# Full-height low-part key tiles in the second block's attention, with the third-phase slot pool split into an attention pool and an output pool

A Trainium2 kernel in Tile, reviewed for correctness before it was run.

## The reference

~~~python
import jax, jax.numpy as jnp
from jax import lax
import numpy as np
import math
D_MODEL = 1024
BATCH = 1
SEQ = 512
DEPTH = 1
EPS = 1e-6
CONV_WIDTH = D_MODEL
CONV_K = 3
GDN_HEADS = 8
GDN_DK = 128
GDN_DV = 128
GDN_CONV_K = 4
GDN_CHUNK = 64
GDN_QK = GDN_HEADS * GDN_DK
GDN_VW = GDN_HEADS * GDN_DV
D_FF = 256 * ((8 * D_MODEL // 3 + 255) // 256)
FFN_CONV_K = 3
IN_SPLITS = (CONV_WIDTH, CONV_WIDTH, CONV_WIDTH, GDN_QK, GDN_QK, GDN_VW, GDN_VW, GDN_HEADS, GDN_HEADS, D_MODEL, D_MODEL)
IN_WIDTH = sum(IN_SPLITS)
def _split_points():
    pts, acc = [], 0
    for w in IN_SPLITS[:-1]:
        acc += w
        pts.append(acc)
    return pts
def rmsnorm(x, g):
    xf = x.astype(jnp.float32)
    y = xf * lax.rsqrt(jnp.mean(xf * xf, axis=-1, keepdims=True) + EPS)
    return (y * g.astype(jnp.float32)).astype(x.dtype)
def l2norm(x):
    return x * lax.rsqrt(jnp.sum(x * x, axis=-1, keepdims=True) + EPS)
def causal_dwconv(x, w):
    K = w.shape[0]
    S = x.shape[1]
    xp = jnp.pad(x, ((0, 0), (K - 1, 0), (0, 0)))
    return sum(xp[:, j:j + S] * w[j] for j in range(K))
def short_conv_branch(bg, cg, xv, conv_w):
    return bg * causal_dwconv(cg * xv, conv_w)
def gated_delta_rule_chunked(q, k, v, g, beta):
    Bsz, S, H, dk = q.shape
    dv = v.shape[-1]
    C = GDN_CHUNK
    N = S // C
    def chunks(t):
        return t.reshape(Bsz, N, C, H, *t.shape[3:]).swapaxes(2, 3)
    q, k, v, g, beta = (chunks(t) for t in (q, k, v, g, beta))
    G = jnp.cumsum(g, axis=-1)
    tril = jnp.tril(jnp.ones((C, C), dtype=bool))
    strict = jnp.tril(jnp.ones((C, C), dtype=bool), -1)
    decay = jnp.exp(jnp.where(tril, G[..., :, None] - G[..., None, :], -jnp.inf))
    k_beta = k * beta[..., None]
    v_beta = v * beta[..., None]
    L = jnp.where(strict, jnp.einsum('bnhid,bnhjd->bnhij', k_beta, k) * decay, 0.0)
    eye = jnp.eye(C, dtype=q.dtype)
    rhs = jnp.concatenate([v_beta, k_beta * jnp.exp(G)[..., None]], axis=-1)
    sol = lax.linalg.triangular_solve(eye + L, rhs, left_side=True, lower=True)
    u, w = sol[..., :dv], sol[..., dv:]
    A_qk = jnp.einsum('bnhid,bnhjd->bnhij', q, k) * decay
    q_dec = q * jnp.exp(G)[..., None]
    G_last = G[..., -1:]
    k_dec = k * jnp.exp(G_last - G)[..., None]
    def step(state, inp):
        q_c, k_c, u_c, w_c, A_c, gl = inp
        v_new = u_c - jnp.einsum('bhcd,bhde->bhce', w_c, state)
        o = jnp.einsum('bhcd,bhde->bhce', q_c, state) + jnp.einsum('bhij,bhje->bhie', A_c, v_new)
        state = state * jnp.exp(gl)[..., None] + jnp.einsum('bhcd,bhce->bhde', k_c, v_new)
        return state, o
    xs = tuple(jnp.moveaxis(t, 1, 0) for t in (q_dec, k_dec, u, w, A_qk, G_last))
    state0 = jnp.zeros((Bsz, H, dk, dv), dtype=q.dtype)
    _, o = lax.scan(step, state0, xs)
    return o.transpose(1, 0, 3, 2, 4).reshape(Bsz, S, H, dv)
def gdn_branch(q, k, v, z, a, b, conv_w, A_log, dt_bias, norm_g):
    Bsz, S, _ = q.shape
    dtype = q.dtype
    f32 = jnp.float32
    qkv = jax.nn.silu(causal_dwconv(jnp.concatenate([q, k, v], axis=-1), conv_w))
    q, k, v = jnp.split(qkv, [GDN_QK, 2 * GDN_QK], axis=-1)
    q = l2norm(q.reshape(Bsz, S, GDN_HEADS, GDN_DK).astype(f32)) * (GDN_DK ** -0.5)
    k = l2norm(k.reshape(Bsz, S, GDN_HEADS, GDN_DK).astype(f32))
    v = v.reshape(Bsz, S, GDN_HEADS, GDN_DV).astype(f32)
    beta = jax.nn.sigmoid(b.astype(f32))
    g = -jnp.exp(A_log.astype(f32)) * jax.nn.softplus(a.astype(f32) + dt_bias.astype(f32))
    o = gated_delta_rule_chunked(q, k, v, g, beta)
    o = o * lax.rsqrt(jnp.mean(o * o, axis=-1, keepdims=True) + EPS) * norm_g.astype(f32)
    o = o * jax.nn.silu(z.reshape(Bsz, S, GDN_HEADS, GDN_DV).astype(f32))
    return o.reshape(Bsz, S, GDN_VW).astype(dtype)
def conv_ffn(h, w_up, conv_w, w_down):
    up = causal_dwconv(h @ w_up, conv_w)
    gate, val = jnp.split(up, [D_FF], axis=-1)
    return (jax.nn.silu(gate) * val) @ w_down
def first_inputs(seed: int = 0) -> dict:
    key = jax.random.key(seed)
    ks = jax.random.split(key, 16)
    f32 = jnp.float32
    nrm = lambda k, shape, scale: jax.random.normal(k, shape, f32) * scale
    x = jax.random.normal(ks[0], (BATCH, SEQ, D_MODEL), f32)
    norm_mix_g = 1.0 + nrm(ks[1], (DEPTH, D_MODEL), 0.02)
    w_in = nrm(ks[2], (DEPTH, D_MODEL, IN_WIDTH), D_MODEL ** -0.5)
    conv_a_w = nrm(ks[3], (DEPTH, CONV_K, CONV_WIDTH), CONV_K ** -0.5)
    gdn_conv_w = nrm(ks[4], (DEPTH, GDN_CONV_K, 2 * GDN_QK + GDN_VW), GDN_CONV_K ** -0.5)
    gdn_A_log = jnp.log(jax.random.uniform(ks[5], (DEPTH, GDN_HEADS), f32, 1.0, 16.0))
    dt = jnp.exp(jax.random.uniform(ks[6], (DEPTH, GDN_HEADS), f32, np.log(1e-3), np.log(1e-1)))
    gdn_dt_bias = dt + jnp.log(-jnp.expm1(-dt))
    gdn_norm_g = 1.0 + nrm(ks[7], (DEPTH, GDN_DV), 0.02)
    w_a_out = nrm(ks[8], (DEPTH, CONV_WIDTH, D_MODEL), CONV_WIDTH ** -0.5)
    w_b_out = nrm(ks[9], (DEPTH, GDN_VW, D_MODEL), GDN_VW ** -0.5)
    w_o = nrm(ks[10], (DEPTH, D_MODEL, D_MODEL), D_MODEL ** -0.5)
    norm_ffn_g = 1.0 + nrm(ks[11], (DEPTH, D_MODEL), 0.02)
    w_up = nrm(ks[12], (DEPTH, D_MODEL, 2 * D_FF), D_MODEL ** -0.5)
    ffn_conv_w = nrm(ks[13], (DEPTH, FFN_CONV_K, 2 * D_FF), FFN_CONV_K ** -0.5)
    w_down = nrm(ks[14], (DEPTH, D_FF, D_MODEL), D_FF ** -0.5)
    norm_final_g = 1.0 + nrm(ks[15], (D_MODEL,), 0.02)
    return {"x": x, "norm_mix_g": norm_mix_g, "w_in": w_in, "conv_a_w": conv_a_w,
            "gdn_conv_w": gdn_conv_w, "gdn_A_log": gdn_A_log, "gdn_dt_bias": gdn_dt_bias,
            "gdn_norm_g": gdn_norm_g, "w_a_out": w_a_out, "w_b_out": w_b_out, "w_o": w_o,
            "norm_ffn_g": norm_ffn_g, "w_up": w_up, "ffn_conv_w": ffn_conv_w, "w_down": w_down,
            "norm_final_g": norm_final_g}
def first_block(x, norm_mix_g, w_in, conv_a_w, gdn_conv_w, gdn_A_log, gdn_dt_bias, gdn_norm_g,
              w_a_out, w_b_out, w_o, norm_ffn_g, w_up, ffn_conv_w, w_down, norm_final_g):
    pts = _split_points()
    for l in range(DEPTH):
        h = rmsnorm(x, norm_mix_g[l])
        proj = h @ w_in[l]
        bg, cg, xv, q, k, v, z, a, b, ga, gb = jnp.split(proj, pts, axis=-1)
        y_a = short_conv_branch(bg, cg, xv, conv_a_w[l]) @ w_a_out[l]
        y_b = gdn_branch(q, k, v, z, a, b, gdn_conv_w[l], gdn_A_log[l], gdn_dt_bias[l],
                         gdn_norm_g[l]) @ w_b_out[l]
        mix = jax.nn.sigmoid(ga) * y_a + jax.nn.sigmoid(gb) * y_b
        x = x + mix @ w_o[l]
        h = rmsnorm(x, norm_ffn_g[l])
        x = x + conv_ffn(h, w_up[l], ffn_conv_w[l], w_down[l])
    return rmsnorm(x, norm_final_g)
CHUNK = 64
HEAD_DIM = 64
POOL_WINDOWS = (2, 4, 8, 16)
POOL_WIDTH = D_MODEL // 4
POOL_GROUP = POOL_WIDTH // len(POOL_WINDOWS)
DSA_WIDTH = 3 * D_MODEL // 8
DSA_HEADS = DSA_WIDTH // HEAD_DIM
FOX_WIDTH = 3 * D_MODEL // 8
FOX_HEADS = FOX_WIDTH // HEAD_DIM
MIX_WIDTH = POOL_WIDTH + DSA_WIDTH + FOX_WIDTH
IDX_HEADS = 8
IDX_DIM = 32
DSA_TOPK_MAX = 256
DSA_QBLOCK = 32
FOX_QBLOCK = 128
RMS_EPS = 1e-6
IN_SIZES = (
    POOL_WIDTH, POOL_WIDTH,
    DSA_WIDTH, DSA_WIDTH, DSA_WIDTH, DSA_WIDTH,
    IDX_HEADS * IDX_DIM, IDX_DIM, IDX_HEADS,
    FOX_WIDTH, FOX_WIDTH, FOX_WIDTH, FOX_WIDTH,
    FOX_HEADS,
)
IN_COLS = 2 * POOL_WIDTH + 4 * DSA_WIDTH + IDX_HEADS * IDX_DIM + IDX_DIM + IDX_HEADS + 4 * FOX_WIDTH + FOX_HEADS
def rmsnorm_2(x, g):
    xf = x.astype(jnp.float32)
    y = xf * lax.rsqrt(jnp.mean(xf * xf, axis=-1, keepdims=True) + RMS_EPS)
    return (y * g.astype(jnp.float32)).astype(x.dtype)
def split_columns(z):
    parts = []
    off = 0
    for n in IN_SIZES:
        parts.append(z[..., off:off + n])
        off += n
    return parts
def pool_mixer(v, w_grp, scale):
    B, L, _ = v.shape
    vf = v.astype(jnp.float32)
    cs = jnp.pad(jnp.cumsum(vf, axis=1), ((0, 0), (1, 0), (0, 0)))
    t = jnp.arange(L)
    outs = []
    for gi, w in enumerate(POOL_WINDOWS):
        sl = slice(gi * POOL_GROUP, (gi + 1) * POOL_GROUP)
        c = cs[:, :, sl]
        lo = jnp.maximum(t + 1 - w, 0)
        win_sum = c[:, t + 1] - c[:, lo]
        cnt = (t + 1 - lo).astype(jnp.float32)[None, :, None]
        outs.append(win_sum / cnt - vf[:, :, sl])
    p = jnp.stack(outs, axis=2).astype(v.dtype)
    y = jnp.einsum('blgc,gcd->blgd', p, w_grp).reshape(B, L, POOL_WIDTH)
    return y * scale
def dsa_mixer(q, k, v, iq, ik, iw, topk):
    B, L, H, dh = q.shape
    n_blocks = L // DSA_QBLOCK
    key_pos = jnp.arange(L)
    sm_scale = 1.0 / math.sqrt(dh)
    gather = jax.vmap(lambda arr, idx: arr[idx])
    def block(bi):
        start = bi * DSA_QBLOCK
        qb = lax.dynamic_slice_in_dim(q, start, DSA_QBLOCK, axis=1)
        iqb = lax.dynamic_slice_in_dim(iq, start, DSA_QBLOCK, axis=1)
        iwb = lax.dynamic_slice_in_dim(iw, start, DSA_QBLOCK, axis=1)
        qpos = start + jnp.arange(DSA_QBLOCK)
        limit = (qpos // CHUNK + 1) * CHUNK
        dots = jnp.einsum('bqhd,bsd->bqhs', iqb, ik).astype(jnp.float32)
        score = jnp.einsum('bqh,bqhs->bqs', iwb.astype(jnp.float32), jax.nn.relu(dots))
        admissible = key_pos[None, None, :] < limit[None, :, None]
        score = jnp.where(admissible, score, -jnp.inf)
        _, sel = lax.top_k(score, topk)
        valid = sel < limit[None, :, None]
        kg = gather(k, sel)
        vg = gather(v, sel)
        s = jnp.einsum('bqhd,bqkhd->bqhk', qb, kg).astype(jnp.float32) * sm_scale
        s = jnp.where(valid[:, :, None, :], s, -jnp.inf)
        p = jax.nn.softmax(s, axis=-1).astype(v.dtype)
        return jnp.einsum('bqhk,bqkhd->bqhd', p, vg)
    o = lax.map(block, jnp.arange(n_blocks))
    return jnp.transpose(o, (1, 0, 2, 3, 4)).reshape(B, L, H, dh)
def fox_mixer(q, k, v, log_f):
    B, L, H, dh = q.shape
    sm_scale = 1.0 / math.sqrt(dh)
    F = jnp.transpose(jnp.cumsum(log_f, axis=1), (0, 2, 1))
    outs = []
    for bi in range(L // FOX_QBLOCK):
        s0 = bi * FOX_QBLOCK
        e = s0 + FOX_QBLOCK
        s = jnp.einsum('bqhd,bkhd->bhqk', q[:, s0:e], k[:, :e]).astype(jnp.float32) * sm_scale
        s = s + F[:, :, s0:e, None] - F[:, :, None, :e]
        mask = jnp.arange(s0, e)[:, None] >= jnp.arange(e)[None, :]
        s = jnp.where(mask[None, None], s, -jnp.inf)
        p = jax.nn.softmax(s, axis=-1).astype(v.dtype)
        outs.append(jnp.einsum('bhqk,bkhd->bqhd', p, v[:, :e]))
    return jnp.concatenate(outs, axis=1)
def second_inputs(seed: int = 0) -> dict:
    key = jax.random.key(seed)
    ks = jax.random.split(key, 9)
    x = jax.random.normal(ks[0], (BATCH, SEQ, D_MODEL), jnp.float32)
    w_in = jax.random.normal(ks[1], (DEPTH, D_MODEL, IN_COLS), jnp.float32) * D_MODEL ** -0.5
    norm_g = 1.0 + 0.02 * jax.random.normal(ks[2], (DEPTH, D_MODEL), jnp.float32)
    pool_w = jax.random.normal(ks[3], (DEPTH, len(POOL_WINDOWS), POOL_GROUP, POOL_GROUP), jnp.float32) * POOL_GROUP ** -0.5
    pool_scale = 1.0 + 0.1 * jax.random.normal(ks[4], (DEPTH, POOL_WIDTH), jnp.float32)
    fox_bf = 3.0 + 0.5 * jax.random.normal(ks[5], (DEPTH, FOX_HEADS), jnp.float32)
    w_out = jax.random.normal(ks[6], (DEPTH, MIX_WIDTH, D_MODEL), jnp.float32) * MIX_WIDTH ** -0.5
    final_g = 1.0 + 0.02 * jax.random.normal(ks[7], (D_MODEL,), jnp.float32)
    return {'x': x, 'w_in': w_in, 'norm_g': norm_g, 'pool_w': pool_w, 'pool_scale': pool_scale,
            'fox_bf': fox_bf, 'w_out': w_out, 'final_g': final_g}
def second_block(x, w_in, norm_g, pool_w, pool_scale, fox_bf, w_out, final_g):
    B, L, _ = x.shape
    topk = min(DSA_TOPK_MAX, L // 4)
    idx_w_scale = IDX_HEADS ** -0.5
    for layer in range(DEPTH):
        h = rmsnorm_2(x, norm_g[layer])
        z = jnp.einsum('bld,dc->blc', h, w_in[layer])
        (pv, pg, dq, dk, dv, dg, iq, ik, iw, fq, fk, fv, fg, ff) = split_columns(z)
        a_out = pool_mixer(pv, pool_w[layer], pool_scale[layer]) * jax.nn.silu(pg)
        b_o = dsa_mixer(dq.reshape(B, L, DSA_HEADS, HEAD_DIM), dk.reshape(B, L, DSA_HEADS, HEAD_DIM),
                        dv.reshape(B, L, DSA_HEADS, HEAD_DIM), iq.reshape(B, L, IDX_HEADS, IDX_DIM),
                        ik, iw * idx_w_scale, topk)
        b_out = b_o.reshape(B, L, DSA_WIDTH) * jax.nn.silu(dg)
        log_f = jax.nn.log_sigmoid(ff.astype(jnp.float32) + fox_bf[layer].astype(jnp.float32))
        c_o = fox_mixer(fq.reshape(B, L, FOX_HEADS, HEAD_DIM), fk.reshape(B, L, FOX_HEADS, HEAD_DIM),
                        fv.reshape(B, L, FOX_HEADS, HEAD_DIM), log_f)
        c_out = c_o.reshape(B, L, FOX_WIDTH) * jax.nn.silu(fg)
        mixed = jnp.concatenate([a_out, b_out, c_out], axis=-1)
        x = x + jnp.einsum('blc,cd->bld', mixed, w_out[layer])
    return rmsnorm_2(x, final_g)
def setup_inputs(seed=0):
    out = dict(first_inputs(seed))
    for name, value in second_inputs(seed + 1).items():
        if name != "x":
            out[name + "_2"] = value
    return out
def reference(
    x, norm_mix_g, w_in, conv_a_w, gdn_conv_w, gdn_A_log, gdn_dt_bias, gdn_norm_g, w_a_out,
    w_b_out, w_o, norm_ffn_g, w_up, ffn_conv_w, w_down, norm_final_g, w_in_2, norm_g_2,
    pool_w_2, pool_scale_2, fox_bf_2, w_out_2, final_g_2,
):
    x = first_block(
        x, norm_mix_g, w_in, conv_a_w, gdn_conv_w, gdn_A_log, gdn_dt_bias, gdn_norm_g, w_a_out,
        w_b_out, w_o, norm_ffn_g, w_up, ffn_conv_w, w_down, norm_final_g,
    )
    return second_block(
        x, w_in_2, norm_g_2, pool_w_2, pool_scale_2, fox_bf_2, w_out_2, final_g_2,
    )
_drawn_inputs = setup_inputs
def setup_inputs(seed=0):
    import zlib
    import numpy as np
    out = dict(_drawn_inputs(seed))
    spreads = {}
    factors = {'gdn_norm_g': 7.622, 'norm_ffn_g': 3.721, 'norm_g_2': 5.373, 'final_g_2': 2.808}
    for name, (base, spread) in spreads.items():
        noise = np.random.default_rng([zlib.crc32(name.encode()), seed]).standard_normal(out[name].shape)
        drawn = base * np.exp(spread * noise) if base else spread * noise
        out[name] = __import__('jax').numpy.asarray(drawn.astype(out[name].dtype))
    for name, factor in factors.items():
        out[name] = (out[name] * factor).astype(out[name].dtype)
    return out
~~~

## The kernel before

This version passed the check below.

Parts that the change does not touch are left out, as marked.

~~~python
from contextlib import ExitStack
import numpy as np
import concourse.bass as bass
import concourse.tile as tile
from concourse import mybir
F32 = mybir.dt.float32
R32 = mybir.dt.float32r
AF = mybir.ActivationFunctionType
OP = mybir.AluOpType
PSUM = bass.MemoryType.PSUM
DRAM = bass.MemoryType.DRAM
S = 512
D = 1024
KD = D // 128
HEADS = 8
FF = 2816
NF = FF // 128
EPS = 1e-6
BIG = 1e30
IN1 = dict(bg=0, cg=1024, xv=2048, q=3072, k=4096, v=5120, z=6144, a=7168, b=7176, ga=7184, gb=8208)
IN2 = dict(pv=(0, 2), pg=(256, 2), dq=(512, 3), dk=(896, 3), dv=(1280, 3), dg=(1664, 3), iq=(2048, 2),
           fq=(2344, 3), fk=(2728, 3), fv=(3112, 3), fg=(3496, 3))
KOUT = [5, 6, 7, 2, 3, 0, 1, 4]
NATT = 3
NPOOL = 20
LPOOL = 4
RES = 6
AHEAD_P, AHEAD_V = 1000, 600
FIRST = [("xv", 0), ("ab", 0), ("xv", 1), ("xv", 2), ("xv", 3)]
NPRE = 5
ZLAG = 1
CONVS = (3, 3, 4, 4, 3, 4, 2, 3)
# ... lines 33 to 37 left out
PCOLS = {}
# ... lines 39 to 43 left out
NPCOL = _n
class Clock:
    SMALL = ("tiny", "hsm", "GT", "fin")
# ... lines 47 to 137 left out
class Slots:
# ... lines 139 to 141 left out
    def get(self, some=None):
# ... lines 143 to 145 left out
        t = pool.tile([128, S], self.dt, name=tag, tag=tag, bufs=1)
# ... lines 147 to 150 left out
class Weights:
    PIECE = 4
# ... lines 153 to 160 left out
    def load(self, n, between=None):
        while self.n_dma < min(n, len(self.items)):
            ap, nk = self.items[self.n_dma]
            t = self.pool.tile([128, 8, 128], F32, name="w_raw", bufs=3)
# ... lines 165 to 172 left out
    def upto(self, n):
        _, act, vec, gps = self.e
        while self.n_split < min(n, len(self.pieces)):
# ... lines 176 to 178 left out
            hi = self.pool.tile([128, self.PIECE, 128], R32, name="w_hi", bufs=4)
            if i not in self.narrow:
                lo = self.pool.tile([128, self.PIECE, 128], R32, name="w_lo", bufs=4)
# ... lines 182 to 197 left out
def build(tc, A, out):
# ... lines 199 to 201 left out
    V, ACT, PE, PL, SP = (Engine(e, k, clock) for e, k in (
# ... lines 203 to 211 left out
    const = ctx.enter_context(tc.tile_pool(name="const", bufs=1))
    ring = ctx.enter_context(tc.tile_pool(name="ring", bufs=1))
    base = ctx.enter_context(tc.tile_pool(name="base", bufs=1))
    psp = ctx.enter_context(tc.tile_pool(name="psp", bufs=1, space=PSUM))
    drp = ctx.enter_context(tc.tile_pool(name="drp", bufs=1, space=DRAM))
    ctx.enter_context(tc.manual_schedule())
    banks = [psp.tile([128, 512], F32, name=f"bank{i}") for i in range(8)]
    MB = Banks(banks[:3])
    SB = Banks(banks[3:])
    def slots(pool, kind, n):
        return [(pool, f"slot_{kind}{i}") for i in range(n)]
    BASE = slots(base, "r", 32)
    TBASE = slots(base, "t", 4)
    XBASE = slots(base, "x", 8)
    X1 = [None] * 8
    pc = const.tile([128, NPCOL], F32, name="pc")
    cm = const.tile([128, 4, 128], F32, name="cm")
    rows = const.tile([128, 24], F32, name="rows")
    ones = const.tile([128, 1], F32, name="ones")
    half = const.tile([128, 4], F32, name="half")
# ... lines 232 to 237 left out
    def add(kind, key, src, idx, nk=8, pieces=None):
        ids = []
        for a, n in (pieces or [(0, nk)]):
            ids.append((len(items), a, n))
            items.append((A[src][idx, :, a:a + n], n))
        tiles.append((kind, key, ids))
# ... lines 244 to 275 left out
    for j in range(8):
        add("wout", j, "w_out2", j)
    n_first = sum(t[0] in ("ab", "q", "k", "v", "z", "xv", "cg", "bg") for t in tiles)
    n_two = sum(len(t[2]) for t in tiles[:-len(ORDER2) - 8])
    def l_engine(i):
        if i == 0 or 2 < i < NPOOL:
# ... lines 282 to 287 left out
    NARROW = {"ab": 16, "misc": 46}
    W = Weights((SP, ACT, V, PL), ring, items, l_engine, {t[2][0][0]: NARROW[t[0]] for t in tiles if t[0] in NARROW})
# ... lines 290 to 292 left out
    def tick(slack=200):
        for t in list(threads):
            for _ in range(4):
# ... lines 296 to 304 left out
                if not ahead:
                    break
    def spawn(g, front=False):
        if front:
            threads.insert(1 if threads and threads[0] is first else 0, g)
        else:
            threads.append(g)
    def await_(cond, what):
        n = 0
        while not cond():
# ... lines 315 to 318 left out
    reserve = [RES]
    def need(n, keep=None):
        while len(FS.free) < n + (reserve[0] if keep is None else keep):
            yield
    def split(src, H, L, eng=None):
        act(H, src)
        (eng or PL).tensor_tensor(out=L, in0=src, in1=H.bitcast(F32), op=OP.subtract)
    def sq_stats(bank, c0, sq, first, last):
        for c in range(4):
            PE.matmul(bank[:, c0 + c:c0 + c + 1], lhsT=sq[:, c * 128:(c + 1) * 128], rhs=ones, start=first, stop=last)
    def bcast_rows(bank, colv):
        for c in range(4):
            PE.matmul(bank[:, c * 128:(c + 1) * 128], lhsT=colv[:, c:c + 1].to_broadcast([128, 128]), rhs=ident,
                      start=True, stop=True)
    tiny = const.tile([128, 64, 4], F32, name="tiny")
# ... lines 334 to 337 left out
    def rsqrt_of(ss, scale, eps, o=None):
# ... lines 339 to 342 left out
        return r
    P1 = ctx.enter_context(ExitStack())
    p1 = P1.enter_context(tc.tile_pool(name="p1", bufs=1))
    PF = slots(p1, "f", 35)
    FS = Slots(PF + XBASE + TBASE + BASE)
    RP = RS = Slots(FS.free, R32)
    TS = Slots([])
    rrow = const.tile([128, 512], F32, name="rrow")
    gcol = const.tile([128, KD], F32, name="gcol")
# ... lines 352 to 357 left out
    def split_xs(*ks):
        for k in ks:
            H, L = RP.get(), RP.get()
            act(H, xs[k], AF.Copy, scale=gcol[:, k:k + 1])
            stt(L, xs[k], gcol[:, k:k + 1], H.bitcast(F32), OP.mult, OP.subtract)
            xg.append((H, L))
    def with_first(a):
# ... lines 365 to 377 left out
    def first_norm():
# ... lines 379 to 405 left out
        for k in range(0, KD, 2):
            stt(xs[k], xs[k], gcol[:, k:k + 1], rrow, OP.mult, OP.mult)
            ptt(xs[k + 1], xs[k + 1], rrow, OP.mult)
            late.append((k, RS.get(), RS.get(), V))
            late.append((k + 1, RS.get(), RS.get(), PL))
            yield
            for k_, H, L, eng in late[-2:]:
                act(H, xs[k_])
            yield 1000
            for k_, H, L, eng in late[-2:]:
                eng.tensor_tensor(out=L, in0=xs[k_], in1=H.bitcast(F32), op=OP.subtract)
                FS.put(xs[k_])
                h1[k_] = (H, L)
    flags = Timed(clock)
    PRE = [t[:2] for t in tiles[:NPRE]]
# ... lines 421 to 424 left out
    GT = const.tile([128, 6, 4, 8], F32, name="GT")
    g_, G_, eG_, dk_, eGl_, be_ = (GT[:, i] for i in range(6))
    def ev_ab(ps):
        pre = ("ab", 0) in PRE
        while pre and "R1" not in flags:
            yield
        s = FS.get()
# ... lines 432 to 472 left out
        V.tensor_copy(G_, b0)
        vtt(wk[10], b1, G_, OP.subtract)
        act(eGl_, b1, AF.Exp)
        act(eG_, G_, AF.Exp)
# ... lines 477 to 485 left out
    onesq = const.tile([128, 128], F32, name="onesq")
    V.memset(onesq, 1.0)
    def ev_qkv(ps, n, h):
        ti = {"q": 0, "k": 8, "v": 16}[n] + h
        yield from need(3)
        u = ps
        pre = (n, h) in PRE
# ... lines 493 to 503 left out
        yield
        yield from need(1)
        t = FS.get()
        act(t, acc, AF.Tanh, scale=0.5)
# ... lines 508 to 511 left out
    def ev_z(ps, h):
        yield from need(1)
        t = FS.get()
        act(t, ps, AF.Tanh, scale=0.5)
# ... lines 516 to 523 left out
    drg = drp.tile([8, 512], F32, name="drg")
    KQ_L = PL
    def head(h):
        d = hd[h]
        while not ("ab" in flags and hstart[0] >= h and len(FS.free) >= 8 + reserve[0]):
            yield
        gr = FS.get()
        SP.dma_start(gr, drg[h:h + 1].to_broadcast([128, 512]))
        yield
        while not ("k" in d and "q" in d and "ab" in flags and len(SB.free) >= 2 and len(FS.free) >= 6):
            yield
        k, q = d["k"], d["q"]
        kc, qc = c3(k), c3(q)
        hstart[0] = h + 1
        kqh, kql = (p1.tile([128, 4, 256], R32, name=n, bufs=1) for n in ("kqh", "kql"))
        for t, o in ((kc, 0), (qc, 128)):
            act(kqh[:, :, o:o + 128], t)
            KQ_L.tensor_tensor(out=kql[:, :, o:o + 128], in0=t, in1=kqh[:, :, o:o + 128].bitcast(F32), op=OP.subtract)
        yield
        while len(SB.free) < 2:
            yield
        bkq = [SB.get() for _ in range(2)]
        for c in range(4):
            o = bkq[c // 2][:, c % 2 * 256:c % 2 * 256 + 256]
            for i, (a, b) in enumerate(((kqh, kqh), (kqh, kql), (kql, kqh))):
                PE.matmul(o, lhsT=a[:, c, :128], rhs=b[:, c], start=(i == 0), stop=(i == 2))
        dd, dT = gr, FS.get()
        eq = FS.get()
        act(eq, gr, AF.Exp)
        vtt(c3(dd), c3(gr), bc4(G_[:, :, h]), OP.subtract)
        vtt(c3(dT), c3(dd), maskt[:, None, :].to_broadcast([128, 4, 128]), OP.add)
        ptt(c3(dd), c3(dd), maskd[:, None, :].to_broadcast([128, 4, 128]), OP.add)
        yield
        act(dT, dT, AF.Exp)
        act(dd, dd, AF.Exp, scale=-1.0)
        while len(SB.free) < 2:
            yield
        bT, bs = SB.get(), SB.get()
# ... lines 562 to 601 left out
        yield
        while not ("v" in d and SB.free):
            yield
        v = d["v"]
# ... lines 606 to 615 left out
        X = d["X"]
        yield from need(2, 0)
        Z, Wt = FS.get(), FS.get()
        V.transpose(out=Z, in_=X)
        yield
        while len(SB.free) < 2:
            yield
        bank = SB.get()
# ... lines 624 to 652 left out
        bk4 = c3(bank)
        yield from need(1, 0)
        o_ = FS.get()
        sso = hsm[:, h, 2]
        for c in range(4):
# ... lines 658 to 666 left out
            if c:
                PE.matmul(bk4[:, 3], lhsT=qc[:, c], rhs=St, start=True, stop=False)
            PE.matmul(bk4[:, 3], lhsT=c3(AT)[:, c], rhs=w, start=not c, stop=True)
            if c == 0:
# ... lines 671 to 691 left out
        yield
        while len(RS.free) < 2:
            yield
        H, L = RS.get(), RS.get()
        split(o_, H, L, PL)
        FS.put(o_, d["z"])
        d["o"] = (H, L)
    hsm = const.tile([128, 8, 3, 4], F32, name="hsm")
    sub_l = p1.tile([128, 32, 32], F32, name="sub_l")
    sub_t = p1.tile([128, 256], F32, name="sub_t")
    PITCH = 128 * 128 + 128
    dr1 = [drp.tile([4, PITCH], F32, name=f"dr1_{i}") for i in range(4)]
    dr2 = [drp.tile([4, PITCH], F32, name=f"dr2_{i}") for i in range(4)]
# ... lines 705 to 709 left out
    def clear_dram():
        z = FS.get()
        PL.memset(z, 0.0)
        yield
        for d in dr2:
            SP.dma_start(in_dram(d), c3(z))
        FS.put(z)
    def subst(h):
        o = 32 * (h % 4)
        sl, st = sub_l[o:o + 16], sub_t[o:o + 16]
        d1, d2 = dr1[h % 4], dr2[h % 4]
        while "nL" not in hd[h] or h > 3 and ("sub", h - 4) not in flags:
            yield
        SP.dma_start(in_dram(d1), c3(hd[h]["nL"]))
        SP.dma_start(sl, blocks(d1))
        yield
        eng, ahead = ((PL, AHEAD_P), (V, AHEAD_V))[h % 2]
        PL.memset(sl.rearrange("p i j -> p (i j)")[:, ::33], 1.0)
        yield
        for j in range(1, 31):
# ... lines 730 to 739 left out
        X = FS.get()
# ... lines 741 to 745 left out
    def ev_xv(ps, j):
        yield from need(1)
        pre = ("xv", j) in PRE
        while pre and "R1" not in flags:
            yield
        t = FS.get()
# ... lines 752 to 759 left out
    def ev_cg(ps, j):
# ... lines 761 to 767 left out
        yield
        yield from need(1)
        a = FS.get()
        act(a, u, AF.Copy, scale=col("conv_a", 16 + j))
# ... lines 772 to 776 left out
    def ev_bg(ps, j):
# ... lines 778 to 784 left out
        yield
        while len(RP.free) < 2:
            yield
        H, L = RP.get(), RP.get()
        split(y, H, L, PL)
        FS.put(y)
        u_[j] = (H, L)
    def ev_wa(ps, j):
        yield from need(1)
        t = FS.get()
        act(t, ps)
# ... lines 796 to 799 left out
    def ev_ga(ps, j):
        yield from need(1)
        t = FS.get()
        act(t, ps, AF.Tanh, scale=0.5)
# ... lines 804 to 810 left out
    def ev_gb(ps, j):
        yield from need(1)
        t = FS.get()
        act(t, ps, AF.Tanh, scale=0.5)
# ... lines 815 to 818 left out
    def ev_wb(ps, j):
# ... lines 820 to 829 left out
        H, L = RP.get(PF), RP.get(PF)
# ... lines 831 to 834 left out
    def load_x():
        for j in range(8):
            while len(FS.free) < 4 or XBASE[j] not in FS.free:
                yield
            X1[j] = FS.get([XBASE[j]])
# ... lines 840 to 848 left out
    def ev_wo(ps, j):
        while j not in xr or len(TS.free) < 2 or sum(t in FS.free for t in BASE) < 2:
            yield
        stt(X1[j], ps, 0.5, X1[j], OP.mult, OP.add)
        MB.put(ps)
        H, L = RP.get(BASE), RP.get(BASE)
        yield
        act(H, X1[j], AF.Copy, scale=col("g_ffn", j))
        stt(L, X1[j], col("g_ffn", j), H.bitcast(F32), OP.mult, OP.subtract)
        x1g[j] = (H, L)
        if sq_acc("f", X1[j]):
            spawn(norm_rows("f"), True)
    accs = {}
    def sq_acc(key, x):
        sq = TS.get()
        n = accs.get(key, (0,))[0]
        last = n == KD - 1
        if last:
            vtt(sq, x, x, OP.mult)
        else:
            ptt(sq, x, x, OP.mult)
        if not n:
            accs[key] = 1, sq
            return False
        acc = accs[key][1]
        (vtt if last else ptt)(acc, acc, sq, OP.add)
        TS.put(sq)
        accs[key] = n + 1, acc
        return last
    def norm_rows(key):
        yield
# ... lines 880 to 890 left out
    def ev_up(ps, kind, j):
        while ("R", "f") not in nstat:
            yield
        ti = j if kind == "gate" else NF + j
        yield from need(1)
        u = FS.get()
        vtt(u, ps, nstat["R", "f"], OP.mult)
        MB.put(ps)
        yield
        yield from need(1)
        a = FS.get()
        act(a, u, AF.Copy, scale=col("ffn_conv", 88 + ti))
# ... lines 903 to 916 left out
        H, L = RS.get(), RS.get()
        split(a, H, L, PL)
        FS.put(a)
        act_[j] = (H, L)
    h2g = Timed(clock)
    def ev_down(ps, j):
# ... lines 923 to 929 left out
        H, L = RS.get(), RS.get()
        act(H, x, AF.Copy, scale=col("g2", j))
        stt(L, x, col("g2", j), H.bitcast(F32), OP.mult, OP.subtract)
        h2g[j] = (H, L)
        if sq_acc("2", x):
# ... lines 935 to 977 left out
    def ev_iq(ps, j):
        yield from wait_r2()
        yield from need(1)
        t = FS.get()
        vtt(t, ps, rrow, OP.mult)
        MB.put(ps)
        yield
        H, L = RS.get(), RS.get()
# ... lines 986 to 988 left out
        for g in range(4):
            q = RS.get()
            for r, src in enumerate((H, H, L)):
                SP.dma_start(q[32 * r:32 * r + 32].bitcast(F32), src[32 * g:32 * g + 32].bitcast(F32))
            B2["iq", 4 * j + g] = q
            yield 10000
        RS.put(H, L)
    drf = drp.tile([6, 512], F32, name="drf")
# ... lines 997 to 1008 left out
    def ev_misc(ps, j):
        yield from wait_r2()
        yield from need(1)
        m = FS.get()
        act(m[:46], ps[64:110])
# ... lines 1014 to 1018 left out
        act(ik[:32], m[:32])
        vtt(ik[32:64], m[:32], ik[:32].bitcast(F32), OP.subtract)
        act(ik[64:96], m[:32])
        B2["ik"] = ik
# ... lines 1023 to 1025 left out
        for c in range(4):
            PE.transpose(bv[:, c, :14], m[32:46, c * 128:(c + 1) * 128], ident[32:46, 32:46])
        yield from need(1)
        w = FS.get()
        iw = misc[:, :32].rearrange("p (c h) -> p c h", c=4)
# ... lines 1031 to 1038 left out
        V.tensor_scalar(out=wk[9], in0=wk[0], scalar1=0.0, scalar2=None, op0=OP.min)
        vtt(wk[9], wk[9], wk[7], OP.subtract)
        yield
        b = SB.get()
        bv = b[:, :24].rearrange("p (c n) -> p c n", c=4)
        for c in range(4):
            PE.matmul(bv[:, c], lhsT=tri, rhs=wk[9][:, c], start=True, stop=(c == 0))
            for cc in range(c):
                PE.matmul(bv[:, c], lhsT=onesq, rhs=wk[9][:, cc], start=False, stop=(cc == c - 1))
        fc = misc[:, 32:56].rearrange("p (c n) -> p c n", c=4)
        V.tensor_copy(fc, bv)
        ft = w[:, 400:424].rearrange("p (c n) -> p c n", c=4)
        V.tensor_scalar(out=ft, in0=bv, scalar1=-1.0, scalar2=None, op0=OP.mult)
        yield
        for c in range(4):
            PE.transpose(b[:6, c * 128:(c + 1) * 128], ft[:, c], ident)
        yield from need(1)
        f = FS.get()
        act(f[:6], b[:6])
        SB.put(b)
        FS.put(w)
        SP.dma_start(drf, f[:6])
        FS.put(f)
        B2["F"] = fc
    def ev_queries(ps, n, j):
        yield from wait_r2()
        yield from need(1)
        t = FS.get()
        stt(t, ps, 0.125, rrow, OP.mult, OP.mult)
        MB.put(ps)
        yield
        yield from need(2)
        q = [FR.get() for _ in range(2)]
        for i in range(2):
            act(q[i][64 * i:64 * i + 64], t[64 * i:64 * i + 64])
        yield
        for i in range(2):
            PL.tensor_tensor(out=q[i][64 - 64 * i:128 - 64 * i], in0=t[64 * i:64 * i + 64],
                             in1=q[i][64 * i:64 * i + 64].bitcast(F32), op=OP.subtract)
        FS.put(t)
        B2[n, j] = q
    def ev_keys(ps, n, j):
        yield from wait_r2()
        yield from need(1)
        t = FS.get()
        vtt(t, ps, rrow, OP.mult)
        MB.put(ps)
        yield
        yield from need(3)
        k = [FR.get() for _ in range(3)]
        for i in range(2):
            for o in (64 * i, 64 - 64 * i):
                act(k[i][o:o + 64], t[64 * i:64 * i + 64])
        yield
        for i in range(2):
            rows_ = slice(64 * i, 64 * i + 64)
            PL.tensor_tensor(out=k[2][rows_], in0=t[rows_], in1=k[i][rows_].bitcast(F32), op=OP.subtract)
        FS.put(t)
        B2[n, j] = k
        if n == "dk":
            return
        while "F" not in B2:
            yield
        yield from need(2)
        f = [FS.get() for _ in range(2)]
        for i in range(2):
            SP.dma_start(f[i], drf[2 * j + i:2 * j + i + 1].to_broadcast([128, 512]))
        B2["fF", j] = f
    def ev_values(ps, n, j):
        yield from wait_r2()
        yield from need(1)
        t = FS.get()
        vtt(t, ps, rrow, OP.mult)
        MB.put(ps)
        yield
        while not SB.free:
            yield
        b = SB.get()
        for c in range(4):
            PE.transpose(c3(b)[:, c], c3(t)[:, c], ident)
        act(t, b)
        SB.put(b)
        B2[n, j] = t
    def ev_gate(ps, n, j):
        yield from wait_r2()
        yield from need(1)
        u = FS.get()
        vtt(u, ps, rrow, OP.mult)
        MB.put(ps)
        yield
        yield from need(1)
        t = FS.get()
        act(t, u, AF.Tanh, scale=0.5)
        yield
        stt(u, t, 1.0, u, OP.add, OP.mult)
        FS.put(t)
        B2[n, j] = u
    def scores(qt):
        while not ("ik" in B2 and "iw" in B2 and ("iq", 7) in B2):
            yield
        w = (qt + 1) * 128
        yield from need(1)
        acc = FS.get()
        for h in range(8):
# ... lines 1143 to 1145 left out
            PE.matmul(b[:, :w], lhsT=B2["iq", h][:96, qt * 128:(qt + 1) * 128], rhs=B2["ik"][:96, :w],
                      start=True, stop=True)
            yield from need(1)
            t = FS.get()
            act(t[:, :w], b[:, :w], AF.Relu)
# ... lines 1151 to 1156 left out
        m8 = top8[:, qt]
        while qt > 1 and ("sel", qt - 1) not in B2:
            yield
        for r in range(16):
# ... lines 1161 to 1164 left out
        B2["sel", qt] = acc
    def score_cleanup():
        while not all(("sc", q) in flags for q in (1, 2, 3)):
            yield
        RS.put(*[B2.pop(("iq", h)) for h in range(8)], B2["ik"])
    units = [(m, j, qt, i) for m in "fd" for j in range(3) for qt in range(4) for i in range(2)]
    obank, done, left = {}, {}, {"f": 3, "d": 3}
    def next_unit():
        if len(FS.free) < 3:
            return None
        for u in units:
            m, j, qt, i = u
            new = (m, j) not in done
            if len(SB.free) < 2 + 2 * new or new and len(obank) >= 2:
                continue
            ok = (m + "q", j) in B2 and (m + "k", j) in B2
            ok = ok and (("fF", j) in B2 if m == "f" else qt == 0 or ("sel", qt) in B2)
            if ok and (m + "v", j) in B2:
                return u
        return None
    def attend():
        while units:
            u = next_unit()
            if u is None:
                yield
                continue
            units.remove(u)
            m, j, qt, i = u
            w = (qt + 1) * 128
            tok = slice(qt * 128, qt * 128 + 128)
            if (m, j) not in done:
                obank[m, j] = SB.get()
                done[m, j] = 0
                spawn(finish(m, j))
            P = FS.get()
            if m == "f":
                mask = FS.get()
                act(mask[:, :w], B2["fF", j][i][:, :w], AF.Identity, bias=B2["F"][:, qt, 2 * j + i:2 * j + i + 1])
                ptt(mask[:, w - 128:w], mask[:, w - 128:w], cmask, OP.add)
                yield 1000
                while len(SB.free) < 2:
                    yield
            else:
                mask = B2["sel", qt] if qt else amask[:, 384:]
            b = SB.get()
            q, k, half_ = B2[m + "q", j][i], B2[m + "k", j], slice(64 * i, 64 * i + 64)
            PE.matmul(b[:, :w], lhsT=q[:, tok], rhs=k[i][:, :w], start=True, stop=False)
            PE.matmul(b[:, :w], lhsT=q[half_, tok], rhs=k[2][half_, :w], start=False, stop=True)
            mx, nm = tcol()[:, 0:1], tcol()[:, 0:1]
            V.tensor_tensor_reduce(out=P[:, :w], in0=b[:, :w], in1=mask[:, :w], scale=1.0, scalar=-3e38, op0=OP.add,
                                   op1=OP.max, accum_out=mx)
            SB.put(b)
            if m == "f":
                FS.put(mask)
            V.tensor_scalar(out=nm, in0=mx, scalar1=-1.0, scalar2=None, op0=OP.mult)
            yield
            act(P[:, :w], P[:, :w], AF.Exp, bias=nm, accum_out=asum[m][:, j, qt, i:i + 1])
            yield
            while not SB.free:
                yield
            b = SB.get()
            for c in range(qt + 1):
                PE.transpose(c3(b)[:, c], c3(P)[:, c], ident)
            act(P[:, :w], b[:, :w])
            SB.put(b)
            yield
            ob = obank[m, j]
            vt = c3(B2[m + "v", j])
            o = qt * 128 + i * 64
            for c in range(qt + 1):
                PE.matmul(ob[:, o:o + 64], lhsT=c3(P)[:, c], rhs=vt[:, c, 64 * i:64 * i + 64],
                          start=(c == 0), stop=(c == qt))
            FS.put(P)
            done[m, j] += 1
            yield
    mixed = Timed(clock)
    def finish(m, j):
        while done[m, j] < 8:
            yield
        rc = arec[m][:, j]
        V.reciprocal(rc, asum[m][:, j])
        while not FS.free:
            yield
        o = FS.get()
        ob = obank.pop((m, j))
        vtt(o.rearrange("p (q h n) -> p q h n", q=4, h=2), ob.rearrange("p (q h n) -> p q h n", q=4, h=2),
            rc[:, :, :, None].to_broadcast([128, 4, 2, 64]), OP.mult)
        SB.put(ob)
        FS.put(*B2.pop((m + "q", j)), *B2.pop((m + "k", j)), B2.pop((m + "v", j)))
        left[m] -= 1
        if m == "f":
            FS.put(*B2.pop(("fF", j)))
        elif not left[m]:
# ... lines 1258 to 1269 left out
        H, L = RS.get(), RS.get()
# ... lines 1271 to 1273 left out
    def ev_pv(ps, j):
        yield from wait_r2()
        yield from need(1)
        v = FS.get()
        vtt(v, ps, rrow, OP.mult)
        MB.put(ps)
        yield
        yield from need(1)
        s, n = FS.get(), 1
        V.tensor_copy(s[:, 0:1], v[:, 0:1])
        ptt(s[:, 1:], v[:, 1:], v[:, :S - 1], OP.add)
        yield
        for lv in range(1, 2 + 2 * j):
            n = 2 ** lv
            p0 = 64 if lv == 1 + 2 * j else 0
            yield from need(1)
            t = FS.get()
            if p0:
# ... lines 1292 to 1298 left out
        V.tensor_scalar(out=s[:, 16:], in0=s[:, 16:], scalar1=pinv[:, j, 16:17], scalar2=None, op0=OP.mult)
        ptt(s, s, v, OP.subtract)
        yield
        b = SB.get()
# ... lines 1303 to 1312 left out
        H, L = RS.get(), RS.get()
        split(g, H, L, PL)
        FS.put(g)
        mixed[j] = (H, L)
# ... lines 1317 to 1326 left out
    def ev_last(ps, s):
        t = slice(256 * s, 256 * s + 256)
        x = X1[7]
        while accs["o"][0] < 7:
# ... lines 1331 to 1351 left out
        yield
        for g, fin in enumerate(last[s]):
            n = fin.shape[1]
            for i in range(n):
                x = X1[3 * g + i][:, t]
                if i == 0:
                    ptt(fin[:, i], x, row[:, t], OP.mult)
                else:
                    stt(fin[:, i], x, col("fin2", 3 * g + i), row[:, t], OP.mult, OP.mult)
            SP.dma_start(out[:, 3 * g:3 * g + n, t], fin)
        flags["out", s] = True
    for h in range(HEADS):
# ... lines 1364 to 1367 left out
    def run(kind, key, ids):
        srcs = {"wa": u_, "wb": {h: hd[h].get("o") for h in range(8)}, "wo": mix_, "gate": x1g, "val": x1g,
                "down": act_, "wout": mixed}
        if kind in KINDS2:
            srcs[kind] = h2g
        if kind == "wb":
            await_(lambda: all("o" in d for d in hd), "heads")
            srcs["wb"] = {h: hd[h]["o"] for h in range(8)}
        pre = (kind, key) in PRE
        src = srcs.get(kind, dict(enumerate(xg)) if pre else h1)
        nk = sum(n for _, _, n in ids)
        await_(lambda: MB.free, ("bank", kind, key))
        if kind == "wout" and key == 7:
            parts = [W.get() for _ in range(2)]
            for s in range(2):
                ps = MB.get()
                t = slice(256 * s, 256 * s + 256)
                for n, kk in enumerate(KOUT):
                    hi, lo, _ = parts[n // 4]
                    H, L = mixed[kk]
                    for i, (a, b) in enumerate(((hi, H), (hi, L), (lo, H))):
                        PE.matmul(ps[:, t], lhsT=a[:, n % 4], rhs=b[:, t], start=(n + i == 0), stop=(n == 7 and i == 2))
                    if n % 2:
                        tick()
# ... lines 1392 to 1395 left out
        n = 0
        kperm = KOUT if kind == "wout" else None
        k0 = 0
        while n < nk:
            hi, lo, cnt = W.get()
            ks = [kperm[k0 + k] if kperm else k0 + k for k in range(cnt)]
            for k, kk in enumerate(ks):
                await_(lambda: kk in src, (kind, key, kk))
                H, L = src[kk]
                PE.matmul(ps, lhsT=hi[:, k], rhs=H, start=(n == 0), stop=False)
                n += 1
                PE.matmul(ps, lhsT=hi[:, k], rhs=L, start=False, stop=(n == nk and kind in NARROW))
                if kind not in NARROW:
                    PE.matmul(ps, lhsT=lo[:, k], rhs=H, start=False, stop=(n == nk))
                if n % 2 == 0 and n < nk:
                    tick()
            k0 += cnt
        ev = {"ab": lambda: ev_ab(ps), "z": lambda: ev_z(ps, key), "xv": lambda: ev_xv(ps, key),
              "cg": lambda: ev_cg(ps, key), "bg": lambda: ev_bg(ps, key), "wa": lambda: ev_wa(ps, key),
              "ga": lambda: ev_ga(ps, key), "gb": lambda: ev_gb(ps, key), "wb": lambda: ev_wb(ps, key),
              "wo": lambda: ev_wo(ps, key), "down": lambda: ev_down(ps, key), "wout": lambda: ev_wout(ps, key)}
        if kind in KINDS2:
            g = KINDS2[kind](ps, key)
# ... lines 1419 to 1427 left out
    for n in ("fq", "dq"):
        KINDS2[n] = lambda ps, j, n=n: ev_queries(ps, n, j)
    for n in ("fk", "dk"):
        KINDS2[n] = lambda ps, j, n=n: ev_keys(ps, n, j)
    for n in ("dv", "fv"):
        KINDS2[n] = lambda ps, j, n=n: ev_values(ps, n, j)
    for n in ("dg", "fg", "pg"):
        KINDS2[n] = lambda ps, j, n=n: ev_gate(ps, n, j)
    for i, (kind, key, ids) in enumerate(tiles):
        run(kind, key, ids)
        if i == NPRE - 1:
            for t in xg:
                RP.put(*t)
        if kind == "wa" and key == 7:
            for j in range(8):
                RP.put(*u_[j])
        if kind == "gb" and key == 7:
            for k in range(8):
                RS.put(*h1[k])
        if kind == "wb" and key == 0:
            spawn(load_x())
        if kind == "wb" and key == 7:
            for d in hd:
                RS.put(*d["o"])
        if kind == "wo" and key == 7:
            for t in range(8):
                RP.put(*mix_[t])
            await_(lambda: all(t in FS.free for t in PF), "first phase")
            reserve[0] = 0
            RS = Slots([t for t in FS.free if t in BASE], R32)
            P1.close()
            P2 = ctx.enter_context(ExitStack())
            p2 = P2.enter_context(tc.tile_pool(name="p2", bufs=1))
            RS.free += slots(p2, "a", 28)
            FS = Slots(slots(p2, "b", 12))
        if kind == "val" and key == NF - 1:
            for j in range(8):
                RS.put(*x1g[j])
        if kind == "down" and key == 7:
            await_(lambda: len(FS.free) == 12, "second phase")
            for j in range(NF):
                RS.put(*act_[j])
            RS.free = [t for t in RS.free if t in BASE]
            P2.close()
            P3 = ctx.enter_context(ExitStack())
            p3 = P3.enter_context(tc.tile_pool(name="p3", bufs=1))
            m2 = p3.tile([128, 2, 512], F32, name="m2")
            amask, cmask = m2[:, 0], m2[:, 1, 384:]
            pw = p3.tile([128, 2, 128], F32, name="pw")
            pinv = p3.tile([128, 2, 17], F32, name="pinv")
            misc = p3.tile([128, 56], F32, name="misc")
            top8 = p3.tile([128, 4, 8], F32, name="top8")
            asum = {m: p3.tile([128, 3, 4, 2], F32, name=f"asum{m}") for m in "fd"}
            arec = {m: p3.tile([128, 3, 4, 2], F32, name=f"arec{m}") for m in "fd"}
            spawn(load_consts())
            FS = Slots(slots(p3, "c", 29))
            FR = Slots(FS.free, R32)
            last = [[p3.tile([128, n, 256], F32, name=f"fin{s}{g}") for g, n in enumerate((3, 3, 2))]
                    for s in range(2)]
            reserve[0] = 4
            for q in (1, 2, 3):
                spawn(scores(q))
            spawn(score_cleanup())
            for _ in range(NATT):
                spawn(attend())
        if kind == ORDER2[-1][0] and key == ORDER2[-1][1]:
            for j in range(8):
                RS.put(*h2g[j])
    await_(lambda: ("out", 0) in flags and ("out", 1) in flags, "output")
    ctx.close()
def _cols(a, n):
    a = np.asarray(a, np.float32).reshape(-1, n, 128)
    return a.transpose(2, 0, 1).reshape(128, -1)
def _pack(w):
    k, n = w.shape
    return np.ascontiguousarray(w.reshape(k // 128, 128, n // 128, 128).transpose(2, 1, 0, 3))
def layouts(inp):
    f = {k: np.asarray(v) for k, v in inp.items()}
    A = {}
    A["x"] = np.ascontiguousarray(f["x"][0].T.reshape(KD, 128, S).transpose(1, 0, 2))
    w = f["w_in"][0]
    ab = np.zeros((D, 128), np.float32)
    ab[:, :16] = w[:, IN1["a"]:IN1["a"] + 16]
    A["w_in"] = _pack(np.concatenate([w[:, :IN1["a"]], w[:, IN1["ga"]:], ab], axis=1))
    A["w_a"], A["w_b"], A["w_o"] = (_pack(f[n][0]) for n in ("w_a_out", "w_b_out", "w_o"))
    A["w_up"], A["w_down"] = _pack(f["w_up"][0]), _pack(f["w_down"][0])
    parts = {"g_mix": _cols(f["norm_mix_g"], 8), "conv_a": _cols(f["conv_a_w"], 8),
             "gdn_conv": _cols(f["gdn_conv_w"], 24), "gdn_g": _cols(f["gdn_norm_g"], 1),
             "g_ffn": _cols(f["norm_ffn_g"], 8), "ffn_conv": _cols(f["ffn_conv_w"], 44),
             "g_fin": _cols(f["norm_final_g"], 8), "g2": _cols(f["norm_g_2"], 8),
             "fin2": _cols(f["final_g_2"], 8), "pscale": _cols(f["pool_scale_2"], 2)}
    A["pcols"] = np.ascontiguousarray(np.concatenate([parts[n] for n in PCOLS], axis=1))
    i = np.arange(128)
    w2 = f["w_in_2"][0]
    t2 = []
    for n, j, _ in ORDER2:
        if n == "misc":
            m = np.zeros((D, 128), np.float32)
            m[:, :40], m[:, 40:46] = w2[:, 2304:2344], w2[:, 3880:3886]
            t2.append(m)
        else:
            c = IN2[n][0] + 128 * j
            t2.append(w2[:, c:c + 128])
    A["w_in2"] = _pack(np.concatenate(t2, axis=1))
    A["w_out2"] = _pack(f["w_out_2"][0].reshape(8, 128, D)[KOUT].reshape(D, D))
    pw = np.zeros((2, 128, 128), np.float32)
    for g in range(4):
        o = 64 * (g % 2)
        pw[g // 2, o:o + 64, o:o + 64] = f["pool_w_2"][0, g]
    A["pool_w"] = np.ascontiguousarray(pw.transpose(1, 0, 2))
    pinv = np.zeros((128, 2, 17), np.float32)
    for g, win in enumerate((2, 4, 8, 16)):
        o = 64 * (g % 2)
        pinv[o:o + 64, g // 2, :16] = 1.0 / np.minimum(np.arange(16) + 1, win)
# ... lines 1542 to 1557 left out
def kernel(**inputs):
    import concourse.bacc as _bacc
    from concourse.bass_utils import run_bass_kernel_spmd as _run
    arrays = {f"in_{n}": a for n, a in layouts(inputs).items()}
    nc = _bacc.Bacc("TRN2", target_bir_lowering=False, num_devices=1)
    A = {n[3:]: nc.dram_tensor(n, a.shape, F32, kind="ExternalInput").ap() for n, a in arrays.items()}
    out = nc.dram_tensor("out_0", (128, KD, S), F32, kind="ExternalOutput").ap()
# ... lines 1565 to 1569 left out
~~~

## The change

The attention score product splits queries and keys into a high and a low float32r part. Each head's low key part now gets its own tile, copied into both 64-row halves, so the second score matmul contracts all 128 rows against the stacked query and also picks up the low-by-low term. To pay for the extra key tile, the work slots grow from 29 to 37 by borrowing the space of the final output tiles. Those output tiles move to a pool opened once attention has handed back every slot, next to four fresh work slots for the last normalisation.

~~~diff
--- before.py
+++ after.py
@@ -1083,17 +1083,18 @@
         t = FS.get()
         vtt(t, ps, rrow, OP.mult)
         MB.put(ps)
         yield
-        yield from need(3)
-        k = [FR.get() for _ in range(3)]
+        yield from need(4)
+        k = [FR.get() for _ in range(4)]
         for i in range(2):
             for o in (64 * i, 64 - 64 * i):
                 act(k[i][o:o + 64], t[64 * i:64 * i + 64])
         yield
         for i in range(2):
             rows_ = slice(64 * i, 64 * i + 64)
-            PL.tensor_tensor(out=k[2][rows_], in0=t[rows_], in1=k[i][rows_].bitcast(F32), op=OP.subtract)
+            for o in (64 * i, 64 - 64 * i):
+                PL.tensor_tensor(out=k[2 + i][o:o + 64], in0=t[rows_], in1=k[i][rows_].bitcast(F32), op=OP.subtract)
         FS.put(t)
         B2[n, j] = k
         if n == "dk":
             return
@@ -1206,11 +1207,11 @@
                     yield
             else:
                 mask = B2["sel", qt] if qt else amask[:, 384:]
             b = SB.get()
-            q, k, half_ = B2[m + "q", j][i], B2[m + "k", j], slice(64 * i, 64 * i + 64)
+            q, k = B2[m + "q", j][i], B2[m + "k", j]
             PE.matmul(b[:, :w], lhsT=q[:, tok], rhs=k[i][:, :w], start=True, stop=False)
-            PE.matmul(b[:, :w], lhsT=q[half_, tok], rhs=k[2][half_, :w], start=False, stop=True)
+            PE.matmul(b[:, :w], lhsT=q[:, tok], rhs=k[2 + i][:, :w], start=False, stop=True)
             mx, nm = tcol()[:, 0:1], tcol()[:, 0:1]
             V.tensor_tensor_reduce(out=P[:, :w], in0=b[:, :w], in1=mask[:, :w], scale=1.0, scalar=-3e38, op0=OP.add,
                                    op1=OP.max, accum_out=mx)
             SB.put(b)
@@ -1479,18 +1480,26 @@
             top8 = p3.tile([128, 4, 8], F32, name="top8")
             asum = {m: p3.tile([128, 3, 4, 2], F32, name=f"asum{m}") for m in "fd"}
             arec = {m: p3.tile([128, 3, 4, 2], F32, name=f"arec{m}") for m in "fd"}
             spawn(load_consts())
-            FS = Slots(slots(p3, "c", 29))
+            P4 = ctx.enter_context(ExitStack())
+            p4 = P4.enter_context(tc.tile_pool(name="p4", bufs=1))
+            FS = Slots(slots(p4, "c", 37))
             FR = Slots(FS.free, R32)
-            last = [[p3.tile([128, n, 256], F32, name=f"fin{s}{g}") for g, n in enumerate((3, 3, 2))]
-                    for s in range(2)]
             reserve[0] = 4
             for q in (1, 2, 3):
                 spawn(scores(q))
             spawn(score_cleanup())
             for _ in range(NATT):
                 spawn(attend())
+        if kind == "wout" and key == 6:
+            await_(lambda: len(FS.free) == 37, "attention")
+            P4.close()
+            P5 = ctx.enter_context(ExitStack())
+            p5 = P5.enter_context(tc.tile_pool(name="p5", bufs=1))
+            FS = Slots(slots(p5, "d", 4))
+            last = [[p5.tile([128, n, 256], F32, name=f"fin{s}{g}") for g, n in enumerate((3, 3, 2))]
+                    for s in range(2)]
         if kind == ORDER2[-1][0] and key == ORDER2[-1][1]:
             for j in range(8):
                 RS.put(*h2g[j])
     await_(lambda: ("out", 0) in flags and ("out", 1) in flags, "output")
~~~

## The check

The check is the build for the chip, then a run in the instruction-level simulator with its race detector on. The run must end, and the outputs must be finite and agree with the reference within bounds. The ways it can end:

A. it passes
B. a data race: two accesses to the same memory (SBUF, PSUM or DRAM) that nothing orders, a PSUM bank conflict among them
C. a semaphore race: a wait that different increments can meet, or an increment or clear that is not ordered with a wait and can change what the wait sees
D. deadlock or hang: instructions wait on each other for ever, whether the build finds the cycle, the simulator stops, or the run times out
E. NaN or inf turns up in an output or on the way
F. wrong values: finite, but they differ from the reference by more than the check allows
G. a read of memory that was never written or still holds another tile's data, or an access out of bounds
H. the build refuses the kernel: no space, an operand or instruction that the hardware rules do not allow, or a check of the builder such as low-precision accumulation
I. the chip stops the program with an error

## The review, before the run

**Score operands.** `q[i]` holds the high query in rows 64i and the low query in the other half. `k[i]` holds the high key in both halves. The new loop writes `k[2 + i][o:o + 64]` for `o` in `(64 * i, 64 - 64 * i)`, so all 128 rows of `k[2]` and `k[3]` are written before `B2[n, j] = k`. The second matmul then gives (qh + ql)·kl; the old one gave only qh·kl. This is at least as accurate, and no row is unwritten.

**Instruction rules.** The GpSimd subtract with output rows shifted by 64 from its inputs already exists in `ev_queries`. Both inputs share `rows_`, the output is a float32r tile, and GpSimd touches only SBUF. Both matmuls are 128 by 128 by at most 512 columns, so one output fits a PSUM bank, as the Trainium skill's "PSUM — Partial Sum Buffer" page requires. The start/stop pair is unchanged.

**Release of the extra key tile.** `finish` does `FS.put(*B2.pop((m + "q", j)), *B2.pop((m + "k", j)), ...)`. The star covers four tiles. `FR` shares `FS.free`, so the slots return to the right list. No remaining use of the old `k[2][half_]` is visible.

**Slot pressure.** There are six key groups (three `fk`, three `dk`), each holding one more slot, so at most 6 more are live against 8 more supplied. When one group asks for its tiles, at most 5 others hold an extra slot. It sees at least 3 more free than before, while its demand rises by only 1 (from 3+4 to 4+4). `next_unit` still needs 3 free, below the reserve of 4. No new starvation follows.

**SBUF space.** 37 slots × 2 KiB is 74 KiB per partition. Before, 29 × 2 KiB plus the output tiles, 2 × 8 × 256 × 4 B = 16 KiB, also made 74 KiB. `p5` takes 8 + 16 = 24 KiB in the region `p4` gives back. The Trainium skill's "SBUF — State Buffer" page counts a fixed budget per partition, and this peak does not rise.

**Pool order.** `p4` opens after `p3` and closes before `p5` opens. Constants, `asum`, `top8` and `misc` stay in `p3`. The P1/P2/P3 hand-overs use the same close-and-reopen pattern, and Tile orders new tiles behind releases of the old ones. `last` is bound after `wout` 6, before `wout` 7 can start `ev_last`.

**The wait for 37 free slots.** The old version never demanded that every third-phase slot return, so an old leak would become a stuck build here. `run("wout", 0)` already needs all of `mixed`, so all `finish` threads have reached their ends. `attend` puts `P` and the fox mask before `done` advances. `fF`, q, k and v return in `finish`, and `elif not left[m]` is the natural place for the `sel` tiles. `ev_misc` visibly returns `w` and `f`. The puts for `m`, `v`, `s`, the `dg` and `fg` gates and `o` fall in unprinted lines, as does the allocation of `ik`. `ik` must come from `RS`, because `score_cleanup` returns it there.

**The four-slot `FS` afterwards.** This place deserves the least trust. `reserve[0]` stays 4, so any later `yield from need(1)` would require 5 free of 4 and never finish. No `need` call appears in the printed part of `ev_last`. `sq_acc` uses `TS`, and the output tiles are separate. Four slots fit two halves with two scratch tiles each, taken directly. The printed code does not fully close this.

**Races.** Every new access goes through Tile tiles. `SB.put(b)` still follows the reduction that reads the bank. No manual semaphore is touched.

Chances: A 82%, B 2%, C 1%, D 7%, E 1%, F 2%, G 2%, H 3%, I 0%.

Forecast: A.

## The result

The version passed the check. It also gave the right result on a Trainium2 chip.

## An earlier try

An earlier version of this change was refused by the build:

~~~text
AssertionError: ('bank', 'dk', 0)
  line 1567, in kernel: build(tc, A, out)
  line 1438, in build: run(kind, key, ids)
  line 1380, in run: await_(lambda: MB.free, ("bank", kind, key))
  line 318, in await_: assert n < 2000, what
~~~

From that version to this one:

~~~diff
--- before.py
+++ after.py
@@ -1475,28 +1475,36 @@
             m2 = p3.tile([128, 2, 512], F32, name="m2")
             amask, cmask = m2[:, 0], m2[:, 1, 384:]
             pw = p3.tile([128, 2, 128], F32, name="pw")
             pinv = p3.tile([128, 2, 17], F32, name="pinv")
             misc = p3.tile([128, 56], F32, name="misc")
             top8 = p3.tile([128, 4, 8], F32, name="top8")
             asum = {m: p3.tile([128, 3, 4, 2], F32, name=f"asum{m}") for m in "fd"}
             arec = {m: p3.tile([128, 3, 4, 2], F32, name=f"arec{m}") for m in "fd"}
             spawn(load_consts())
-            FS = Slots(slots(p3, "c", 29))
+            P4 = ctx.enter_context(ExitStack())
+            p4 = P4.enter_context(tc.tile_pool(name="p4", bufs=1))
+            FS = Slots(slots(p4, "c", 37))
             FR = Slots(FS.free, R32)
-            last = [[p3.tile([128, n, 256], F32, name=f"fin{s}{g}") for g, n in enumerate((3, 3, 2))]
-                    for s in range(2)]
             reserve[0] = 4
             for q in (1, 2, 3):
                 spawn(scores(q))
             spawn(score_cleanup())
             for _ in range(NATT):
                 spawn(attend())
+        if kind == "wout" and key == 6:
+            await_(lambda: len(FS.free) == 37, "attention")
+            P4.close()
+            P5 = ctx.enter_context(ExitStack())
+            p5 = P5.enter_context(tc.tile_pool(name="p5", bufs=1))
+            FS = Slots(slots(p5, "d", 4))
+            last = [[p5.tile([128, n, 256], F32, name=f"fin{s}{g}") for g, n in enumerate((3, 3, 2))]
+                    for s in range(2)]
         if kind == ORDER2[-1][0] and key == ORDER2[-1][1]:
             for j in range(8):
                 RS.put(*h2g[j])
     await_(lambda: ("out", 0) in flags and ("out", 1) in flags, "output")
     ctx.close()
 def _cols(a, n):
     a = np.asarray(a, np.float32).reshape(-1, n, 128)
     return a.transpose(2, 0, 1).reshape(128, -1)
 def _pack(w):
~~~

## Which parts matter

Each of these was run through the same check:

- the change without its part at lines 1210 to 1212 (from `q, k, half_ = B2[m + "q", j][i], B2[m + "k", j], slice(64 * i, 64 * i `) of the kernel before: passed the check

## Why

**Slot supply.** The earlier try decides this point. It had the same key and matmul changes but kept `FS = Slots(slots(p3, "c", 29))`, and the build stopped with `AssertionError: ('bank', 'dk', 0)`. This version differs from it only in the pools: the slots move to their own pool and grow to 37, and after a wait for all of them a later pool holds `last` and four slots.

In code order, evacuation threads of earlier tiles come first. In the printed third-phase evacuators of this kind, `MB.put(ps)` follows `yield from need(1)`, which with `reserve[0] = 4` asks for five free slots. `run("dk", 0)` comes later and waits at `await_(lambda: MB.free, ("bank", kind, key))`. So the later tile waits for banks held by earlier evacuators, and those most likely wait for slots.

Query, key and value slots return only in `finish`, after eight units. A `d` unit cannot start before its `dk` tile exists. The exact holders are not shown, since `ORDER2` and several evacuators are not printed.

With six key groups holding one slot more each, at most six more are live. The pool gained eight.

**Space.** 29 × 2 KiB plus 16 KiB of output tiles is 74 KiB per partition, and 37 × 2 KiB is also 74 KiB. The new pool `p5` needs 8 + 16 = 24 KiB, after `P4.close()`.

**Hand-over.** `await_(lambda: len(FS.free) == 37, "attention")` lets `P4.close()` run only when every slot is back. The passing build shows that none of the 37 slots was still held at that point. `last` is bound after `run("wout", 6)` and before `run("wout", 7)`, the tile that `ev_last` serves, as its `X1[7]` shows; the lines that start it are not printed. A single missing slot in `finish`, for example releasing three of the four key tiles, would leave this wait unmet. That was not run.

**Tail.** In the printed code `reserve[0]` stays 4 while the last pool has four slots. Any `need(1)` there would ask for five. The passing build shows that nothing in the tail is stuck on such a wait.

**Operands.** `k[2 + i][o:o + 64]` is written for both values of `o`, so `rhs=k[2 + i][:, :w]` reads 128 written rows. Writing only one half would make the second matmul read 64 rows that this tile never wrote: bytes of an earlier tile or memory never written, both of which the simulator refuses to read. That was not run.

**What the check cannot see.** The run without lines 1210 to 1212 keeps `rhs=k[2][half_, :w]`. For `i = 1` this reads rows 64 to 127 of `k[2]`, which the new loop fills with the low part of head 0, not of head 1. That version passed as well. So the bounds admit a wrong low key term on every second head, and the pass does not prove the new second matmul's small terms. Their correctness rests on reading the code. No run above measures whether the added low-by-low term improves accuracy, nor what the change does to speed.

## On a chip

This version gave the right result on a Trainium2 chip, so its main product and pool hand-over hold there for that run. On order among the eight GpSimd cores, the Trainium skill's "GPSIMD Engine Reference" page says consecutive instructions there are no barrier between cores, and one of each pair of new subtracts writes rows 64 away from the ones it reads. The page's hazard is a read of what another core wrote in the preceding instruction; the inputs `t` and `k[i]` are not written by GpSimd, so these subtracts do not read one another's output. The low key term remains weakly tested on the chip too if its comparison used similar bounds, which nothing shown states.

## The review in hindsight

The forecast was right, and the step that decided it was the slot count: "at most 6 more are live against 8 more supplied". The earlier try confirms that this was a place where the change could break, since the same key tiles with 29 slots stopped the build.

The review also found the two waits that mattered afterwards: all 37 slots returned, and no `need` call left once only four slots remain. It marked the second as open, and the passing build closed it.

One step was looser than it sounds. "No new starvation follows" compares the two versions as if all other slot holders stayed the same. The threads take slots as soon as enough are free, so a larger pool can also admit other work earlier. The count makes the result likely, and the build showed it.

On the operands the review traced the rows correctly. It did not ask whether the check could notice a wrong low part. The run with the old matmul shows one wrong low part that it does not notice.

## What to carry to other kernels

When a change makes a long-lived result hold one more slot, multiply by the results live at once and compare with the pool, including any reserve that waiting threads add. The same key change was refused with 29 slots and built with 37. When the correction term of a split-precision product changes, do not take a pass as proof of that term: here a version that paired one head's query with another head's low key part passed too. Trace such a term row by row, or test it alone.
